# A change to a kernel

A Trainium2 kernel in Tile. Each change is traced through the code before it is run; then its result is given, and at the end why.

## The inputs

From the reference program:

~~~python
D_MODEL = 1024
BATCH = 1
SEQ = 1024
DEPTH = 1
HEAD_DIM = 64
A_Q_HEADS = 8
A_KV_HEADS = 2
B_HEADS = 8
D_MIX = (A_Q_HEADS + B_HEADS) * HEAD_DIM
A_Q_W = A_Q_HEADS * HEAD_DIM
A_KV_W = A_KV_HEADS * HEAD_DIM
B_W = B_HEADS * HEAD_DIM
D_IN = A_Q_W + 2 * A_KV_W + 3 * B_W
WINDOW = 128
BLOCK = 128
ROT_DIMS = HEAD_DIM // 4
ROPE_THETA = 500000.0
GRID_W = 64
NA_ROWS_MAX = 8
NA_COLS = 16
N_EXPERTS = 32
TOP_K = 4
D_FF = 1024
SWIGLU_LIMIT = 7.0
SWIGLU_ALPHA = 1.702
MOE_BLOCK = 128
EPS = 1e-5
NEG = -1e30
kernel_name = "hybrid_swa_natten_moe_adaln"
_first_inputs = setup_inputs
_narrow_inputs = setup_inputs
_drawn_inputs = setup_inputs
def setup_inputs(seed: int = 0) -> dict:
    key = jax.random.key(seed)
    ks = jax.random.split(key, 20)
    f32 = jnp.float32
    nrm = lambda k, shape, sc: jax.random.normal(k, shape, f32) * sc
    return {
        "x": nrm(ks[0], (BATCH, SEQ, D_MODEL), 1.0),
        "c": nrm(ks[1], (BATCH, D_MODEL), 1.0),
        "w_ada": nrm(ks[2], (DEPTH, D_MODEL, 6 * D_MODEL), D_MODEL ** -0.5),
        "b_ada": nrm(ks[3], (DEPTH, 6 * D_MODEL), 0.02),
        "w_in": nrm(ks[4], (DEPTH, D_MODEL, D_IN), D_MODEL ** -0.5),
        "sink": nrm(ks[5], (DEPTH, A_Q_HEADS), 1.0),
        "rpb": nrm(ks[6], (DEPTH, B_HEADS, 2 * NA_ROWS_MAX - 1, 2 * NA_COLS - 1), 0.5),
        "g_out_a": 1.0 + nrm(ks[7], (DEPTH, A_Q_W), 0.02),
        "g_out_b": 1.0 + nrm(ks[8], (DEPTH, B_W), 0.02),
        "w_out": nrm(ks[9], (DEPTH, D_MIX, D_MODEL), D_MIX ** -0.5),
        "w_router": nrm(ks[10], (DEPTH, D_MODEL, N_EXPERTS), D_MODEL ** -0.5),
        "b_router": nrm(ks[11], (DEPTH, N_EXPERTS), 0.01),
        "w_gate_up": nrm(ks[12], (DEPTH, N_EXPERTS, D_MODEL, 2 * D_FF), D_MODEL ** -0.5),
        "b_gate_up": nrm(ks[13], (DEPTH, N_EXPERTS, 2 * D_FF), 0.01),
        "w_down": nrm(ks[14], (DEPTH, N_EXPERTS, D_FF, D_MODEL), D_FF ** -0.5),
        "b_down": nrm(ks[15], (DEPTH, N_EXPERTS, D_MODEL), 0.01),
        "g_final": 1.0 + nrm(ks[16], (D_MODEL,), 0.02),
    }
def setup_inputs(seed=0):
    import zlib
    import numpy as np
    out = dict(_first_inputs(seed))
    spreads = {}
    factors = {}
    for name, (base, spread) in spreads.items():
        noise = np.random.default_rng([zlib.crc32(name.encode()), seed]).standard_normal(out[name].shape)
        drawn = base * np.exp(spread * noise) if base else spread * noise
        out[name] = __import__('jax').numpy.asarray(drawn.astype(out[name].dtype))
    for name, factor in factors.items():
        out[name] = (out[name] * factor).astype(out[name].dtype)
    return out
def setup_inputs(seed=0):
    out = dict(_narrow_inputs(seed))
    wider = {'sink': 6.69,
     'g_out_a': 3.14,
     'g_out_b': 3.15,
     'b_gate_up': 12.0,
     'b_down': 12.0,
     'g_final': 3.26}
    for name, times in wider.items():
        mean = out[name].mean()
        out[name] = (mean + times * (out[name] - mean)).astype(out[name].dtype)
    return out
def setup_inputs(seed=0):
    import zlib
    import numpy as np
    out = dict(_drawn_inputs(seed))
    spreads = {}
    factors = {}
    for name, (base, spread) in spreads.items():
        noise = np.random.default_rng([zlib.crc32(name.encode()), seed]).standard_normal(out[name].shape)
        drawn = base * np.exp(spread * noise) if base else spread * noise
        out[name] = __import__('jax').numpy.asarray(drawn.astype(out[name].dtype))
    for name, factor in factors.items():
        out[name] = (out[name] * factor).astype(out[name].dtype)
    return out
~~~

## The kernel

This version passes the check below. Parts that the changes do not touch are left out, as marked.

~~~python
import numpy as np
import concourse.bass as bass
from concourse import mybir
F32 = mybir.dt.float32
F32R = mybir.dt.float32r
I32 = mybir.dt.int32
U32 = mybir.dt.uint32
AF = mybir.ActivationFunctionType
ALU = mybir.AluOpType
AX = mybir.AxisListType
PSUM = bass.MemoryType.PSUM
DRAM = bass.MemoryType.DRAM
D = 1024
S = 1024
NT = 8
KD = 8
E = 32
FF = 1024
EPS = 1e-5
NEG = -1e30
# ... lines 21 to 29 stand in the diff
    pos = np.arange(S, dtype=np.float32)
    inv = (np.float32(500000.0) ** (-np.arange(0, 16, 2, dtype=np.float32) / np.float32(16.0))).astype(np.float32)
    ang = (pos[:, None] * inv[None, :]).astype(np.float32)
    cos, sin = np.cos(ang).astype(np.float32), np.sin(ang).astype(np.float32)
    rope = np.concatenate([cos, cos, -sin, sin], axis=1).astype(np.float32)
    c["rope"] = np.ascontiguousarray(rope.reshape(NT, 128, 32).transpose(1, 0, 2))
    qi = np.arange(128)[:, None]
    kj = np.arange(384)[None, :]
    c["mask_a"] = np.where(np.abs(kj - 128 - qi) <= 128, 0.0, NEG).astype(np.float32)
    col = np.arange(64)
    cs = np.clip(col - 8, 0, 48)
    ok = (col[None, :] >= cs[:, None]) & (col[None, :] < cs[:, None] + 16)
    mc = np.where(ok, 0.0, NEG).astype(np.float32)
    c["mask_c"] = np.concatenate([mc, mc], axis=0)
    m9 = np.zeros((128, 9, 64), np.float32)
    m9[:64, 8] = NEG
    m9[64:, 0] = NEG
    c["mask_i"] = m9
    c["lower"] = (np.arange(128)[:, None] < np.arange(128)[None, :]).astype(np.float32)
    c["iota_e"] = np.tile(np.arange(32, dtype=np.float32), (128, 1))
    c["iota_p"] = np.arange(128, dtype=np.float32)[:, None].copy()
# ... lines 51 to 57 stand in the diff
    def __init__(self, tc, nc, args, dbg=None):
        self.tc, self.nc = tc, nc
        self.dbg = dbg or {}
        self.__dict__.update(args)
        self.scat = []
    def mm3(self, ps, lh, ll, rh, rl, start, stop):
        mm = self.nc.tensor.matmul
        mm(ps, lh, rh, start=start, stop=False)
        mm(ps, ll, rh, start=False, stop=False)
        mm(ps, lh, rl, start=False, stop=stop)
    def split(self, hi, lo, src, eng_lo=None):
        nc = self.nc
        nc.scalar.activation(hi, src, AF.Copy)
        (eng_lo or nc.vector).tensor_tensor(lo, src, hi.bitcast(F32), op=ALU.subtract)
    def run(self):
        tc, nc = self.tc, self.nc
        with tc.tile_pool(name="dr", bufs=1, space=DRAM) as dr, tc.tile_pool(name="cp", bufs=1) as cp:
            self.d_q = dr.tile([512, S], F32, name="d_q")
            self.d_k = dr.tile([512, S], F32, name="d_k")
            self.d_v = dr.tile([S, 512], F32, name="d_v")
            self.d_b = dr.tile([120, 64 * 128], F32, name="d_b")
            self.d_mod = dr.tile([1, 4096], F32, name="d_mod")
            self.d_x2 = dr.tile([S, D], F32, name="d_x2")
            self.d_h2 = dr.tile([ROWS, D], F32, name="d_h2")
            self.d_y = dr.tile([ROWS, D], F32, name="d_y")
            self.d_l = dr.tile([E * PITCH, 2], I32, name="d_l")
            self.d_it = dr.tile([128, 2], I32, name="d_it")
            self.idt = cp.tile([128, 128], F32, name="idt")
            nc.sync.dma_start(self.idt, self.ident)
            self.eps = cp.tile([128, 1], F32, name="eps")
            nc.vector.memset(self.eps, EPS)
            self.ones = cp.tile([128, 128], F32, name="ones")
            nc.vector.memset(self.ones, 1.0)
            self.ord_i = cp.tile([1, 32], I32, name="ord_i")
            self.n_i = cp.tile([1, 1], I32, name="n_i")
            ap = tc.alloc_tile_pool(name="ap", bufs=1, side="right")
            self.oA = [ap.tile([128, S], F32, name=f"oA{k}") for k in range(4)]
            self.proj_and_a()
            with tc.tile_pool(name="op", bufs=1, reuse_waits="tile") as op:
                self.oh = op.tile([128, KD, S], F32R, name="oh")
                self.ol = op.tile([128, KD, S], F32R, name="ol")
                self.sq = op.tile([128, 2, S], F32, name="sq")
                self.attention_b(op)
                ap.release()
                if self.dbg.get("stop") != "pre":
                    self.out_proj()
            if self.dbg.get("stop") == "pre":
# ... lines 105 to 108 left out
    def proj_and_a(self):
        tc, nc = self.tc, self.nc
        V, A, P, T = nc.vector, nc.scalar, nc.gpsimd, nc.tensor
        with (
            tc.tile_pool(name="hp", bufs=1) as hp,
            tc.tile_pool(name="ps", bufs=2, space=PSUM) as ps,
        ):
            self.ps = ps
            hh = hp.tile([128, KD, S], F32R, name="hh")
            hl = hp.tile([128, KD, S], F32R, name="hl")
# ... lines 119 to 121 left out
            with tc.tile_pool(name="xp", bufs=1) as xp:
# ... lines 123 to 126 left out
                xt = []
                for i in range(NT):
                    t = xp.tile([128, D], F32, name="xt", bufs=8)
# ... lines 130 to 150 left out
                acc = xp.tile([128, 2048], F32, name="acc")
# ... lines 152 to 164 left out
                for half in range(2):
                    for k in range(KD):
                        pt = ps.tile([128, 512], F32, name="pt")
# ... lines 168 to 175 left out
            with tc.tile_pool(name="pp", bufs=1) as pp:
# ... lines 177 to 186 left out
                kh = pp.tile([128, 2, S], F32R, name="kh")
# ... lines 188 to 192 left out
                wh, wl = self.w_chunk(512)
                for i in range(NT):
# ... lines 195 to 202 left out
                    pt = ps.tile([128, 512], F32, name="pt")
# ... lines 204 to 209 left out
                for g in range(2):
                    wh, wl = self.w_chunk(256 * g)
# ... lines 212 to 214 left out
                for n in range(2):
                    wh, wl = self.w_chunk(1792 + 256 * n)
                    for i in range(NT):
                        p = ps.tile([128, 512], F32, name="pm")
                        self.t_form(p[:, :256], i, wh, wl, slice(0, 256))
                        st = pp.tile([128, 512], F32, name="st", bufs=3)
                        A.activation(st[:, :256], p[:, :256], AF.Copy)
                        nc.sync.dma_start(self.d_v[i * 128:(i + 1) * 128, n * 256:(n + 1) * 256], st[:, :256])
                for n in range(2):
                    for d, c0, sc in ((self.d_q, 768, 0.125), (self.d_k, 1280, 1.0)):
                        wh, wl = self.w_chunk(c0 + 256 * n)
                        for f in range(2):
                            for t in range(2):
                                p = ps.tile([128, 512], F32, name="pm")
                                fs, ts = slice(f * 128, f * 128 + 128), slice(t * 512, t * 512 + 512)
                                for k in range(KD):
                                    self.mm3(p, wh[:, k, fs], wl[:, k, fs], hh[:, k, ts], hl[:, k, ts], k == 0, k == 7)
                                st = pp.tile([128, 512], F32, name="st", bufs=3)
# ... lines 233 to 235 left out
    def w_chunk(self, c0):
        nc, pp = self.nc, self.pp
        lo = pp.tile([128, KD, 256], F32R, name="wlo", bufs=2)
        hi = pp.tile([128, KD, 256], F32R, name="whi", bufs=2)
        for kk in range(2):
            ks = slice(4 * kk, 4 * kk + 4)
            raw = pp.tile([128, 4, 256], F32, name="wraw", bufs=2)
# ... lines 243 to 250 left out
    def rope_op(self, t, i):
        P = self.nc.gpsimd
# ... lines 253 to 260 left out
    def q_tile(self, i, wh, wl):
# ... lines 262 to 267 left out
        pt = ps.tile([128, 512], F32, name="pt")
# ... lines 269 to 273 left out
        for u in range(2):
            src = ptv[64 * u:64 * u + 64]
# ... lines 276 to 278 left out
    def att_a(self, i, g, q):
        nc, pp, ps = self.nc, self.pp, self.ps
        V, A, T = nc.vector, nc.scalar, nc.tensor
        kh, kl, vh, vl = self.kA
# ... lines 283 to 307 left out
        for n in range(nk):
            pt = ps.tile([128, 512], F32, name="pt")
# ... lines 310 to 317 left out
        ts = slice(i * 128, (i + 1) * 128)
# ... lines 319 to 321 left out
    def ada_rest(self, ccol):
        nc, pp, ps = self.nc, self.pp, self.ps
        V = nc.vector
        brow = pp.tile([1, 1024], F32, name="brow", bufs=1)
        for n in range(4):
            c0 = 2048 + 1024 * n
            acc = pp.tile([128, 1024], F32, name="aacc", bufs=1)
# ... lines 329 to 362 left out
    def attention_b(self, op):
        tc, nc = self.tc, self.nc
        V, A, P, T = nc.vector, nc.scalar, nc.gpsimd, nc.tensor
        with (
            tc.tile_pool(name="bp", bufs=2, reuse_waits="tile") as bp,
            tc.tile_pool(name="pb", bufs=2, space=PSUM) as pb,
        ):
# ... lines 370 to 377 left out
            pt = pb.tile([128, 512], F32, name="ptb")
# ... lines 379 to 384 left out
            for i in range(NT):
                raw = bp.tile([128, 512], F32, name="vBr")
                nc.sync.dma_start(raw, self.d_v[i * 128:(i + 1) * 128, :])
                self.split(vh[:, i, :], vl[:, i, :], raw, P)
            for h in range(8):
                te = bp.tile([128, 14, 64], F32, name="te")
                for u in range(2):
                    src = bass.AP(tensor=self.d_b.tensor, offset=self.d_b.offset + (h * 15 + 1 - u) * 8192 + 63,
# ... lines 393 to 407 left out
                kh = bp.tile([128, S], F32R, name="kBh")
                kl = bp.tile([128, S], F32R, name="kBl")
                self.split(kh, kl, kr)
                for i in range(NT):
                    if i < 2:
                        k0, w, b = 0, 512, te[:, 6 - 2 * i:14 - 2 * i, :]
                    elif i < 6:
                        k0, w, b = 128 * (i - 2), 576, ti
                    else:
                        s0 = 2 if i == 6 else 0
                        k0, w, b = 512, 512, te[:, s0:s0 + 8, :]
# ... lines 419 to 421 left out
    def att_b(self, bp, pb, h, i, q, kh, kl, vh, vl, k0, w, bias, o2):
        nc = self.nc
        V, A, T = nc.vector, nc.scalar, nc.tensor
        ts = slice(i * 128, (i + 1) * 128)
# ... lines 426 to 441 left out
        pt = pb.tile([128, 512], F32, name="ptb")
# ... lines 443 to 447 left out
        if nk == 5:
            pt = pb.tile([128, 512], F32, name="ptb")
# ... lines 450 to 458 left out
        A.activation(o2[64 * u:64 * u + 64, ts], o[:64, 0:128], AF.Copy)
    def out_proj(self):
        tc, nc = self.tc, self.nc
        V, A, P, T = nc.vector, nc.scalar, nc.gpsimd, nc.tensor
        idt, ones = self.idt, self.ones
        with (
            tc.tile_pool(name="qp", bufs=1, reuse_waits="tile") as qp,
            tc.tile_pool(name="pq", bufs=1, space=PSUM) as pq,
        ):
            bc = {}
            for n, nm in enumerate(("gate_m", "shift_f", "scale_f")):
                bc[nm] = qp.tile([128, D], F32, name=nm)
                nc.sync.dma_start(bc[nm], self.d_mod[0:1, 1024 * n:1024 * n + 1024].to_broadcast([128, 1024]))
            V.tensor_scalar(bc["scale_f"], bc["scale_f"], 1.0, None, op0=ALU.add)
            wr = qp.tile([128, KD, 32], F32, name="wr")
# ... lines 474 to 476 left out
            bd = qp.tile([32, D], F32, name="bd")
            nc.sync.dma_start(bd, self.b_down[0])
            lo32 = qp.tile([128, 128], F32, name="lo32")
            nc.sync.dma_start(lo32, self.lower)
            ie = qp.tile([128, 32], F32, name="ie")
            nc.sync.dma_start(ie, self.iota_e)
            ip = qp.tile([128, 1], F32, name="ip")
            nc.sync.dma_start(ip, self.iota_p)
            cap = qp.tile([128, 32], F32, name="cap")
            nc.sync.dma_start(cap, self.caps)
            nc.sync.dma_start(self.d_l, self.lst0)
# ... lines 488 to 495 stand in the diff
                raw = qp.tile([128, D], F32, name="wor", bufs=2)
                nc.sync.dma_start(raw, self.w_out[0, k * 128:(k + 1) * 128, :])
                self.split(wh[:, k, :], wl[:, k, :], raw, P if k % 2 else V)
            sqr = qp.tile([128, 2, NT], F32, name="sqr")
            ps2 = pq.tile([128, 512], F32, name="pt", bufs=2)
            psv = ps2[:, 0:32].rearrange("p (a i t) -> p a i t", a=2, t=2)
            for a in range(2):
                for i in range(NT):
                    T.matmul(psv[:, a, i, :], self.sq[:, a, i * 128:(i + 1) * 128], ones[:, 0:2], start=True, stop=True)
            A.activation(sqr, psv[:, :, :, 0], AF.Sqrt, bias=self.eps, scale=1.0 / 512)
# ... lines 506 to 508 left out
            for i in range(NT):
                ts = slice(i * 128, (i + 1) * 128)
                xt = qp.tile([128, D], F32, name="xt", bufs=2)
                nc.sync.dma_start(xt, self.x[0, ts, :])
                ya = qp.tile([128, D], F32, name="ya", bufs=2)
                for m in range(2):
                    cs = slice(512 * m, 512 * m + 512)
                    pp = [pq.tile([128, 512], F32, name="pab", bufs=4) for _ in range(2)]
                    for a in range(2):
                        for k in range(4):
                            self.mm3(pp[a], self.oh[:, 4 * a + k, ts], self.ol[:, 4 * a + k, ts], wh[:, 4 * a + k, cs], wl[:, 4 * a + k, cs],
                                     k == 0, k == 3)
                    A.activation(ya[:, cs], pp[0], AF.Copy, scale=sqr[:, 0, i:i + 1])
                    V.scalar_tensor_tensor(ya[:, cs], pp[1], sqr[:, 1, i:i + 1], ya[:, cs], op0=ALU.mult, op1=ALU.add)
                P.tensor_tensor(ya, ya, bc["gate_m"], op=ALU.mult)
# ... lines 524 to 532 left out
                ht = qp.tile([128, KD, 128], F32, name="ht", bufs=2)
                for m in range(2):
                    pt = pq.tile([128, 512], F32, name="pt", bufs=2)
# ... lines 536 to 546 left out
    def route(self, qp, pr, i, macc, lo32, ie, ip, bd, pq):
        nc = self.nc
        V, A, P, T = nc.vector, nc.scalar, nc.gpsimd, nc.tensor
# ... lines 550 to 568 left out
        V.tensor_reduce(mk, oh.rearrange("p j e -> p e j"), axis=AX.X, op=ALU.add)
# ... lines 570 to 572 left out
        V.tensor_tensor(rk, oh, pr[:, None, 192:224].to_broadcast([128, 4, 32]), op=ALU.mult)
        V.tensor_reduce(w[:, 4, :], rk, axis=AX.X, op=ALU.add)
        pi = qp.tile([128, 4], I32, name="pi", bufs=2)
        V.scalar_tensor_tensor(pi, ixf, float(PITCH), w[:, 4, :], op0=ALU.mult, op1=ALU.add)
        V.tensor_tensor(macc, macc, mk, op=ALU.add)
        pair = qp.tile([128, 4, 2], I32, name="pair", bufs=2)
        V.tensor_scalar(pair[:, :, 0], ip.to_broadcast([128, 4]), float(128 * i), None, op0=ALU.add)
        V.tensor_copy(pair.bitcast(F32)[:, :, 1], gt)
        for j in range(4):
            s = nc.gpsimd.indirect_dma_start(out=self.d_l, out_offset=bass.IndirectOffsetOnAxis(ap=pi[:, j:j + 1], axis=0),
                                             in_=pair[:, j, :], in_offset=None)
            for o in self.scat:
                self.tc.declare_no_dep(s.ins, o.ins, reason="other rows of the lists")
            self.scat.append(s)
        V.tensor_tensor(oh, oh, gt[:, :, None].to_broadcast([128, 4, 32]), op=ALU.mult)
        gd = qp.tile([128, 32], F32, name="gd", bufs=2)
        V.tensor_reduce(gd, oh.rearrange("p j e -> p e j"), axis=AX.X, op=ALU.add)
        T.transpose(pr[:32, 256:384], gd, self.idt)
        gT = qp.tile([32, 128], F32, name="gT", bufs=2)
        V.tensor_copy(gT, pr[:32, 256:384])
        yi = qp.tile([128, D], F32, name="yi", bufs=2)
        for m in range(2):
            pb = pq.tile([128, 512], F32, name="pab", bufs=4)
            T.matmul(pb, gT, bd[:, 512 * m:512 * m + 512], start=True, stop=True)
            A.activation(yi[:, 512 * m:512 * m + 512], pb, AF.Copy)
        nc.sync.dma_start(self.d_y[i * 128:(i + 1) * 128, :], yi)
    def rank(self, qp, pq, macc, ie, ip, cap):
        nc = self.nc
        V, A, P, T = nc.vector, nc.scalar, nc.gpsimd, nc.tensor
        pc = pq.tile([128, 512], F32, name="pr", bufs=2)
        T.matmul(pc[:, 0:32], self.ones, macc, start=True, stop=True)
        T.matmul(pc[:32, 32:34], macc, self.ones[:, 0:2], start=True, stop=True)
        w = qp.tile([128, 12, 32], F32, name="rw")
        col = qp.tile([32, 4], F32, name="rcol")
        V.tensor_scalar(w[:, 0, :], ie, -1.0, 31.0, op0=ALU.mult, op1=ALU.add)
        V.scalar_tensor_tensor(w[:32, 1, :], pc[:32, 0:32], 32.0, w[:32, 0, :], op0=ALU.mult, op1=ALU.add)
        V.tensor_scalar(col[:, 0:1], ip[:32], -1.0, 31.0, op0=ALU.mult, op1=ALU.add)
        V.scalar_tensor_tensor(col[:, 1:2], pc[:32, 32:33], 32.0, col[:, 0:1], op0=ALU.mult, op1=ALU.add)
        V.tensor_scalar(w[:32, 2, :], w[:32, 1, :], col[:, 1:2], None, op0=ALU.is_gt)
        V.tensor_reduce(col[:, 2:3], w[:32, 2, :], axis=AX.X, op=ALU.add)
        V.tensor_scalar(w[:32, 3, :], ie[:32], col[:, 2:3], None, op0=ALU.is_equal)
        V.tensor_copy(col[:, 3:4], pc[:32, 32:33])
        T.matmul(pc[:, 64:96], ip[:32].to_broadcast([32, 128]), w[:32, 3, :], start=True, stop=True)
        V.tensor_copy(self.ord_i, pc[0:1, 64:96])
        T.matmul(pc[:, 96:128], col[:, 3:4].to_broadcast([32, 128]), w[:32, 3, :], start=True, stop=True)
# ... lines 618 to 621 left out
        V.tensor_tensor(w[:, 6, :], cnt, cap, op=ALU.subtract)
        th = qp.tile([128, 8], F32, name="thr")
        V.tensor_scalar(th, ie[:, 0:8], 128.0, None, op0=ALU.mult)
        g8 = qp.tile([128, 32, 8], F32, name="g8")
        V.tensor_tensor(g8, w[:, 6, :, None].to_broadcast([128, 32, 8]), th[:, None, :].to_broadcast([128, 32, 8]),
                        op=ALU.is_gt)
        nb = w[:, 7, :]
        V.tensor_reduce(nb, g8, axis=AX.X, op=ALU.add)
        V.tensor_reduce(th[:, 0:1], nb, axis=AX.X, op=ALU.add)
        V.tensor_copy(self.n_i, th[0:1, 0:1])
        T.transpose(pc[:32, 128:256], nb, self.idt)
# ... lines 633 to 637 left out
        st = w[:, 8, :]
        V.tensor_copy(st, pc[:, 256:288])
        V.tensor_tensor(w[:, 9, :], st, nb, op=ALU.add)
        V.tensor_scalar(w[:, 9, :], w[:, 9, :], ip, None, op0=ALU.is_gt)
        V.tensor_scalar(w[:, 10, :], st, ip, None, op0=ALU.is_le)
        V.tensor_tensor(w[:, 9, :], w[:, 9, :], w[:, 10, :], op=ALU.mult)
        it = qp.tile([128, 2], F32, name="itf")
        V.tensor_tensor(w[:, 10, :], w[:, 9, :], order, op=ALU.mult)
        V.tensor_reduce(it[:, 0:1], w[:, 10, :], axis=AX.X, op=ALU.add)
        V.tensor_scalar(w[:, 11, :], st, ip, None, op0=ALU.subtract)
        V.scalar_tensor_tensor(w[:, 11, :], w[:, 11, :], -128.0, cap, op0=ALU.mult, op1=ALU.add)
        V.tensor_tensor(w[:, 11, :], w[:, 11, :], w[:, 9, :], op=ALU.mult)
        V.tensor_reduce(it[:, 1:2], w[:, 11, :], axis=AX.X, op=ALU.add)
# ... lines 651 to 695 stand in the diff
                n, kind, c, kh = seq[m]
                e = reg(n)
                t = wp.tile([128, 4, 512], F32, name="wr", bufs=RAW)
                rows = slice(512 * kh, 512 * kh + 512)
                if kind == "g":
                    w = self.w_gate_up[0]
                    for u in range(2):
                        nc.sync.dma_start(
                            t[:, :, 256 * u:256 * u + 256],
                            w[bass.ds(e, 1), rows, 1024 * u + 256 * c:1024 * u + 256 * c + 256]
                            .rearrange("a (k p) n -> p (a k) n", p=128))
                else:
                    w = self.w_down[0]
                    nc.sync.dma_start(t, w[bass.ds(e, 1), rows, 512 * c:512 * c + 512]
# ... lines 710 to 812 stand in the diff
        with (
            tc.tile_pool(name="rp", bufs=1) as rp,
            tc.tile_pool(name="pr", bufs=1, space=PSUM) as pr,
        ):
            end = nc.values_load(self.n_i[0:1, 0:1], min_val=0, max_val=MAXITEMS)
            with tc.For_i(0, end, 1) as i:
                it = rp.tile([1, 2], I32, name="it")
                nc.sync.dma_start(it, self.d_it[bass.ds(i, 1), :])
                e = nc.sync.value_load(it[0:1, 0:1], min_val=0, max_val=E - 1)
                off = nc.sync.value_load(it[0:1, 1:2], min_val=0, max_val=PITCH - 128)
                ls = rp.tile([128, 2], I32, name="ls")
                lv = self.d_l.rearrange("(e s) t -> e s t", e=E)
                nc.sync.dma_start(ls, lv[bass.ds(e, 1), bass.ds(off, 128), :].rearrange("a s t -> (a s) t"))
                bias = rp.tile([128, 2048], F32, name="bias")
                nc.sync.dma_start(bias[0:1, :], self.b_gate_up[0][bass.ds(e, 1), :])
                P.partition_broadcast(bias, bias[0:1, :])
                x = rp.tile([128, D], F32, name="x")
                P.indirect_dma_start(out=x, out_offset=None, in_=self.d_h2,
                                     in_offset=bass.IndirectOffsetOnAxis(ap=ls[:, 0:1], axis=0))
                h = rp.tile([128, FF], F32, name="h")
                def transposed(src):
                    t = rp.tile([128, KD, 128], F32, name="t", bufs=2)
                    for m in range(2):
                        pt = pr.tile([128, 512], F32, name="pt", bufs=2)
                        for k in range(4):
                            T.transpose(pt[:, k * 128:(k + 1) * 128], src[:, (4 * m + k) * 128:(4 * m + k + 1) * 128],
                                        self.idt)
                        V.tensor_copy(t[:, 4 * m:4 * m + 4, :], pt.rearrange("p (k t) -> p k t", k=4))
                    return t
                xt = transposed(x)
                for f in range(4):
                    w = rp.tile([128, KD, 512], F32, name="w", bufs=2)
                    for u in range(2):
                        c0 = 1024 * u + 256 * f
                        nc.sync.dma_start(w[:, :, 256 * u:256 * u + 256],
                                          self.w_gate_up[0][bass.ds(e, 1), :, c0:c0 + 256]
                                          .rearrange("a (k p) n -> p (a k) n", p=128))
                    p = pr.tile([128, 512], F32, name="p", bufs=2)
                    for k in range(KD):
                        T.matmul(p, xt[:, k, :], w[:, k, :], start=k == 0, stop=k == KD - 1)
                    g = rp.tile([128, 512], F32, name="g", bufs=2)
                    V.tensor_tensor(g.rearrange("p (u n) -> p u n", u=2), p.rearrange("p (u n) -> p u n", u=2),
                                    bias.rearrange("p (u n) -> p u n", u=2)[:, :, 256 * f:256 * f + 256], op=ALU.add)
# ... lines 856 to 858 left out
                    A.activation(sg, g[:, 0:256], AF.Sigmoid, scale=ALPHA)
                    V.tensor_tensor(sg, sg, g[:, 0:256], op=ALU.mult)
                    V.scalar_tensor_tensor(h[:, 256 * f:256 * f + 256], g[:, 256:512], 1.0, sg, op0=ALU.add, op1=ALU.mult)
                ht = transposed(h)
                y = rp.tile([128, D], F32, name="y")
                for c in range(2):
                    w = rp.tile([128, KD, 512], F32, name="w", bufs=2)
                    nc.sync.dma_start(w, self.w_down[0][bass.ds(e, 1), :, 512 * c:512 * c + 512]
                                      .rearrange("a (k p) n -> p (a k) n", p=128))
                    p = pr.tile([128, 512], F32, name="p", bufs=2)
                    for k in range(KD):
                        T.matmul(p, ht[:, k, :], w[:, k, :], start=k == 0, stop=k == KD - 1)
                    A.activation(y[:, 512 * c:512 * c + 512], p, AF.Copy, scale=ls.bitcast(F32)[:, 1:2])
                P.indirect_dma_start(out=self.d_y, out_offset=bass.IndirectOffsetOnAxis(ap=ls[:, 0:1], axis=0),
                                     in_=y, in_offset=None, compute_op=ALU.add)
    def finish(self):
        tc, nc = self.tc, self.nc
        V, A, P, T = nc.vector, nc.scalar, nc.gpsimd, nc.tensor
        with tc.tile_pool(name="fp", bufs=1, reuse_waits="tile") as fp:
            gf = fp.tile([128, D], F32, name="gf")
            nc.sync.dma_start(gf, self.d_mod[0:1, 3072:4096].to_broadcast([128, 1024]))
            gn = fp.tile([128, D], F32, name="gn")
            nc.sync.dma_start(gn, self.g_final.to_broadcast([128, 1024]))
            for i in range(NT):
                ts = slice(i * 128, (i + 1) * 128)
                x2 = fp.tile([128, D], F32, name="x2", bufs=8)
                nc.sync.dma_start(x2, self.d_x2[ts, :])
                y = fp.tile([128, D], F32, name="yf", bufs=4)
                nc.sync.dma_start(y, self.d_y[ts, :])
                V.tensor_tensor(y, y, gf, op=ALU.mult)
                P.tensor_tensor(x2, x2, y, op=ALU.add)
                ss = fp.tile([128, 2], F32, name="ssf", bufs=4)
                A.activation(y, x2, AF.Square, accum_out=ss[:, 0:1])
                A.activation(ss[:, 1:2], ss[:, 0:1], AF.Sqrt, bias=self.eps, scale=1.0 / D)
                V.reciprocal(ss[:, 1:2], ss[:, 1:2])
                V.scalar_tensor_tensor(y, x2, ss[:, 1:2], gn, op0=ALU.mult, op1=ALU.mult)
                nc.sync.dma_start(self.out[0, ts, :], y)
_INS = ['x', 'c', 'w_ada', 'b_ada', 'w_in', 'sink', 'rpb', 'g_out_a', 'g_out_b', 'w_out', 'w_router', 'b_router',
        'w_gate_up', 'b_gate_up', 'w_down', 'b_down', 'g_final']
def kernel(**inputs):
    import concourse.bacc as bacc
# ... lines 900 to 903 left out
    for name in _INS:
        a = np.ascontiguousarray(inputs[name])
# ... lines 906 to 908 left out
    for name, a in arrays.items():
        args[name[3:]] = nc.dram_tensor(name, a.shape, mybir.dt.from_np(a.dtype), kind="ExternalInput").ap()
    args["out"] = nc.dram_tensor("out", (1, S, D), F32, kind="ExternalOutput").ap()
# ... lines 912 to 915 left out
~~~

## The check

Each version is built for the chip and then run in the instruction-level simulator with its race detector on. The run must end, and the outputs must be finite and agree with the reference within bounds. A version can fail by a data race, a semaphore race, a deadlock, NaN or inf, wrong values, a read of memory that it has not written, or a refusal by the build. The simulator fills memory that was never written with NaN and refuses most reads of bytes that still belong to an earlier tile. Tile gives a tile its slot at its first write; tiles of one tag take their slots in the order in which the code first writes them, while other ready work may be reordered; a deadlock over slots is found when the kernel is built.

## Change 1, to the kernel above

~~~diff
--- before.py
+++ after.py
@@ -21,9 +21,44 @@
 LIM = 7.0
 ALPHA = 1.702
 PITCH = 1152
-ROWS = 1152
+ROWS = S + PITCH
 MAXITEMS = 64
-PLAN = [640, 512, 512, 384, 384] + [256] * 5 + [128] * 22
+PLAN = [576, 512, 448, 320, 320, 256, 256, 256, 192, 192] + [128] * 8 + [64] * 14
+def visits():
+    v = []
+    for r, cap in enumerate(PLAN):
+        off = 0
+        while off < cap:
+            end = min(cap, off + 512)
+            blocks = []
+            while off < end:
+                n = 128 if end - off >= 128 else 64
+                blocks.append((off, n))
+                off += n
+            v.append(("H" if len(blocks) > 1 else "L", r, blocks))
+    return v
+def merged(vis):
+    cost = lambda n: sum(2.75 if b[1] == 128 else 1.85 for b in vis[n][2])
+    streams = []
+    for st in "HL":
+        q = []
+        for n, v in enumerate(vis):
+            if v[0] == st:
+                q += [(n, "g", f, kh) for f in range(4) for kh in range(2)]
+                q += [(n, "d", c, kh) for c, kh in
+                      ([(0, 0), (0, 1), (1, 0), (1, 1)] if st == "H" else [(0, 0), (1, 0), (0, 1), (1, 1)])]
+        streams.append(q)
+    hq, lq = streams
+    out, pe = [], 0.0
+    rate = (len(hq) + len(lq)) / sum(cost(p[0]) for p in hq + lq)
+    i = j = 0
+    while i < len(hq) or j < len(lq):
+        heavy = j >= len(lq) or (i < len(hq) and len(out) >= pe * rate)
+        p = hq[i] if heavy else lq[j]
+        i, j = i + heavy, j + (not heavy)
+        out.append(p)
+        pe += cost(p[0])
+    return out
 def constants():
     c = {}
     c["ident"] = np.eye(128, dtype=np.float32)
@@ -51,7 +86,7 @@
     caps = np.array(PLAN, np.float32)
     c["caps"] = np.tile(caps, (128, 1)).astype(np.float32)
     dummy = np.zeros((E * PITCH, 2), np.int32)
-    dummy[:, 0] = S + np.arange(E * PITCH) % 128
+    dummy[:, 0] = S + np.arange(E * PITCH) % PITCH
     c["lst0"] = dummy
     return c
 class Kernel:
@@ -488,8 +523,9 @@
             zero = qp.tile([128, 128], F32, name="zero")
             P.memset(zero, 0.0)
             for d in (self.d_h2, self.d_y):
-                nc.sync.dma_start(d[S:ROWS].rearrange("p (a b) -> p a b", b=128),
-                                  zero[:, None, :].to_broadcast([128, 8, 128]))
+                for r in range(S, ROWS, 128):
+                    nc.sync.dma_start(d[r:r + 128].rearrange("p (a b) -> p a b", b=128),
+                                      zero[:, None, :].to_broadcast([128, 8, 128]))
             wl = qp.tile([128, KD, D], F32R, name="wol")
             wh = qp.tile([128, KD, D], F32R, name="woh")
             for k in range(KD):
@@ -651,45 +687,27 @@
         iti = qp.tile([128, 2], I32, name="iti")
         V.tensor_copy(iti, it)
         nc.sync.dma_start(self.d_it, iti)
-    def visits(self):
-        v = []
-        for r, cap in enumerate(PLAN):
-            off = 0
-            while off < cap:
-                blocks = []
-                while off < cap and len(blocks) < 3:
-                    blocks.append((off, 128))
-                    off += 128
-                v.append((r, blocks))
-        heavy = [u for u in v if len(u[1]) > 1]
-        light = [u for u in v if len(u[1]) == 1]
-        out = []
-        for n, u in enumerate(heavy):
-            out.append(u)
-            a, b = n * len(light) // len(heavy), (n + 1) * len(light) // len(heavy)
-            out += light[a:b]
-        return out
     def experts(self):
         tc, nc = self.tc, self.nc
         V, A, P, T = nc.vector, nc.scalar, nc.gpsimd, nc.tensor
-        vis = self.visits()
+        RAW, HOT, LOOK = 4, 3, 2
+        vis = visits()
+        seq = merged(vis)
+        M = len(seq)
+        nxt, prev = {}, {}
+        for st in "HL":
+            mine = [n for n, v in enumerate(vis) if v[0] == st]
+            for x, y in zip(mine, mine[1:]):
+                nxt[x], prev[y] = y, x
+        regs, raw, cooked, lists, blk = {}, {}, {}, {}, {}
+        lv = self.d_l.rearrange("(e s) t -> e s t", e=E)
         with (
             tc.tile_pool(name="wp", bufs=1, reuse_waits="tile") as wp,
             tc.tile_pool(name="pw", bufs=1, space=PSUM) as pw,
         ):
-            self.wp, self.pw = wp, pw
-            RAW, HI = 6, 3
-            seq = []
-            for n, (r, blocks) in enumerate(vis):
-                seq += [(n, "g", f, kh) for f in range(4) for kh in range(2)]
-                if len(blocks) == 1:
-                    seq += [(n, "d", c, kh) for kh in range(2) for c in range(2)]
-                else:
-                    seq += [(n, "d", c, kh) for c in range(2) for kh in range(2)]
-            regs, raw, cooked, blk = {}, {}, {}, {}
             def reg(n):
                 if n not in regs:
-                    r = vis[n][0]
+                    r = vis[n][1]
                     regs[n] = nc.sync.value_load(self.ord_i[0:1, r:r + 1], min_val=0, max_val=E - 1)
                 return regs[n]
             def load(m):
@@ -710,103 +728,169 @@
                                       .rearrange("a (k p) n -> p (a k) n", p=128))
                 raw[m] = t
             def cook(m):
-                lo = wp.tile([128, 4, 512], F32R, name="wl", bufs=HI)
-                hi = wp.tile([128, 4, 512], F32R, name="wh", bufs=HI)
-                self.split(hi, lo, raw.pop(m), P if m % 4 == 3 else V)
+                lo = wp.tile([128, 4, 512], F32R, name="wl", bufs=HOT)
+                hi = wp.tile([128, 4, 512], F32R, name="wh", bufs=HOT)
+                self.split(hi, lo, raw.pop(m), P if m % 3 == 2 else V)
                 cooked[m] = (hi, lo)
-            def prep(n):
-                r, blocks = vis[n]
+            def get_lists(n):
+                st, r, blocks = vis[n]
                 e = reg(n)
-                bs = []
-                brow = wp.tile([1, 2048], F32, name="brow", bufs=1)
-                nc.sync.dma_start(brow, self.b_gate_up[0][bass.ds(e, 1), :])
-                bias = wp.tile([128, 2048], F32, name="bias", bufs=2)
-                P.partition_broadcast(bias, brow)
-                lv = self.d_l.rearrange("(e s) t -> e s t", e=E)
+                ls = []
                 for off, nt in blocks:
-                    ls = wp.tile([128, 2], I32, name="ls", bufs=8)
-                    nc.sync.dma_start(ls, lv[bass.ds(e, 1), off:off + 128, :].rearrange("a s t -> (a s) t"))
-                    xg = wp.tile([128, D], F32, name="xg", bufs=2)
-                    P.indirect_dma_start(out=xg, out_offset=None, in_=self.d_h2,
-                                         in_offset=bass.IndirectOffsetOnAxis(ap=ls[:, 0:1], axis=0))
-                    bs.append(dict(ls=ls, xg=xg, bias=bias))
-                blk[n] = bs
+                    t = wp.tile([128, 2], I32, name="ls" + st, bufs=12 if st == "H" else 4)
+                    for p0 in range(0, 128, nt):
+                        nc.sync.dma_start(t[p0:p0 + nt], lv[bass.ds(e, 1), off:off + nt, :].rearrange("a s t -> (a s) t"))
+                    ls.append(t)
+                lists[n] = ls
+            def get_bias(n):
+                st = vis[n][0]
+                bias = wp.tile([128, 2048], F32, name="bias" + st, bufs=1)
+                nc.sync.dma_start(bias[0:1, :], self.b_gate_up[0][bass.ds(reg(n), 1), :])
+                P.partition_broadcast(bias, bias[0:1, :])
+                for b in blk[n]:
+                    b["bias"] = bias
+            def get_rows(n, j):
+                st, r, blocks = vis[n]
+                off, nt = blocks[j]
+                ls = lists[n][j]
+                xg = wp.tile([128, D], F32, name="xg", bufs=2)
+                P.indirect_dma_start(out=xg[:nt], out_offset=None, in_=self.d_h2,
+                                     in_offset=bass.IndirectOffsetOnAxis(ap=ls[:nt, 0:1], axis=0))
+                blk.setdefault(n, []).append(dict(st=st, nt=nt, ls=ls, xg=xg))
+            def turn(src, dst, nt, k0):
+                n = src.shape[1] // 128
+                hi, lo = dst
+                step = 512 // nt
+                for m in range(0, n, step):
+                    c = min(step, n - m)
+                    pt = pw.tile([128, 512], F32, name="pt", bufs=2)
+                    for k in range(c):
+                        T.transpose(pt[:, k * nt:(k + 1) * nt], src[:, (m + k) * 128:(m + k + 1) * 128],
+                                    self.idt[:nt, :nt])
+                    self.split(hi[:, k0 + m:k0 + m + c, :], lo[:, k0 + m:k0 + m + c, :],
+                               pt[:, :c * nt].rearrange("p (k t) -> p k t", k=c))
+            def parts(name, b):
+                st = b["st"]
+                bufs = 4 if st == "H" else 2 if name == "x" else 1
+                if b["nt"] == 128:
+                    t = wp.tile([128, 2, KD, 128], F32R, name=name + "f", tag=name + st, bufs=bufs)
+                    return t, (t[:, 0], t[:, 1])
+                t = wp.tile([128, KD, 128], F32R, name=name + "s", tag=name + st, bufs=bufs)
+                return t, (t[:, :, 0:64], t[:, :, 64:128])
             def xform(b):
-                xh = wp.tile([128, KD, 128], F32R, name="xh", bufs=4)
-                xl = wp.tile([128, KD, 128], F32R, name="xl", bufs=4)
-                for m in range(2):
-                    pt = pw.tile([128, 512], F32, name="pt", bufs=2)
-                    for k in range(4):
-                        T.transpose(pt[:, k * 128:(k + 1) * 128], b["xg"][:, (4 * m + k) * 128:(4 * m + k + 1) * 128],
-                                    self.idt)
-                    self.split(xh[:, 4 * m:4 * m + 4, :], xl[:, 4 * m:4 * m + 4, :],
-                               pt.rearrange("p (k t) -> p k t", k=4))
-                b["x"] = (xh, xl)
-                b["h"] = (wp.tile([128, KD, 128], F32R, name="hh", bufs=4),
-                          wp.tile([128, KD, 128], F32R, name="hl", bufs=4))
+                b["xt"], b["x"] = parts("x", b)
+                turn(b["xg"][:b["nt"]], b["x"], b["nt"], 0)
             def glu(b, p, f):
-                t = wp.tile([128, 512], F32, name="t", bufs=2)
-                a = wp.tile([128, 256], F32, name="a", bufs=2)
+                nt = b["nt"]
+                t = wp.tile([128, 512], F32, name="t", bufs=2)[:nt]
+                a = wp.tile([128, 256], F32, name="a", bufs=2)[:nt]
                 bv = b["bias"].rearrange("p (u n) -> p u n", u=2)[:, :, 256 * f:256 * f + 256]
-                V.tensor_tensor(t.rearrange("p (u n) -> p u n", u=2), p.rearrange("p (u n) -> p u n", u=2), bv, op=ALU.add)
+                t2 = t.rearrange("p (u n) -> p u n", u=2)
+                V.tensor_tensor(t2, p[128 - nt:128].rearrange("p (u n) -> p u n", u=2), bv[128 - nt:128], op=ALU.add)
+                if nt == 64:
+                    V.tensor_tensor(t, p[0:64], t, op=ALU.add)
                 V.tensor_scalar(t[:, 0:256], t[:, 0:256], LIM, None, op0=ALU.min)
                 V.tensor_scalar(t[:, 256:512], t[:, 256:512], LIM, -LIM, op0=ALU.min, op1=ALU.max)
                 A.activation(a, t[:, 0:256], AF.Sigmoid, scale=ALPHA)
                 V.tensor_tensor(a, a, t[:, 0:256], op=ALU.mult)
                 V.scalar_tensor_tensor(a, t[:, 256:512], 1.0, a, op0=ALU.add, op1=ALU.mult)
-                pt = pw.tile([128, 512], F32, name="pt", bufs=2)
-                for u in range(2):
-                    T.transpose(pt[:, u * 128:(u + 1) * 128], a[:, u * 128:(u + 1) * 128], self.idt)
-                hh, hl = b["h"]
-                self.split(hh[:, 2 * f:2 * f + 2, :], hl[:, 2 * f:2 * f + 2, :],
-                           pt[:, 0:256].rearrange("p (k t) -> p k t", k=2))
+                if "h" not in b:
+                    b["ht"], b["h"] = parts("h", b)
+                turn(a, b["h"], nt, 2 * f)
+            def leave(b, p, c):
+                nt = b["nt"]
+                if "y" not in b:
+                    b["y"] = wp.tile([128, D], F32, name="y", bufs=2)
+                y = b["y"][:nt, 512 * c:512 * c + 512]
+                g = b["ls"].bitcast(F32)[:, 1:2]
+                A.activation(y, p[128 - nt:128], AF.Copy, scale=g[128 - nt:128])
+                if nt == 64:
+                    V.scalar_tensor_tensor(y, p[0:64], g[0:64], y, op0=ALU.mult, op1=ALU.add)
+                b["left"] = b.get("left", 0) + 1
+                if b["left"] == 2:
+                    s = P.indirect_dma_start(
+                        out=self.d_y, out_offset=bass.IndirectOffsetOnAxis(ap=b["ls"][:nt, 0:1], axis=0),
+                        in_=b["y"][:nt], in_offset=None, compute_op=ALU.add)
+                    mine = b["mates"]
+                    for o in mine:
+                        tc.declare_no_dep(s.ins, o.ins, reason="other rows")
+                    mine.append(s)
             def mm(m):
                 n, kind, c, kh = seq[m]
+                st = vis[n][0]
                 hi, lo = cooked.pop(m)
+                mm = T.matmul
                 for b in blk[n]:
-                    lh, ll = b["x"] if kind == "g" else b["h"]
                     if kh == 0:
-                        b["p", kind, c] = pw.tile([128, 512], F32, name="acc", bufs=6)
+                        b["p", kind, c] = pw.tile([128, 512], F32, name="acc" + st, bufs=4 if st == "H" else 2)
                     p = b["p", kind, c]
-                    for k in range(4):
-                        kk = 4 * kh + k
-                        self.mm3(p, lh[:, kk, :], ll[:, kk, :], hi[:, k, :], lo[:, k, :], kk == 0, kk == 7)
+                    if b["nt"] == 128:
+                        lh, ll = b["x"] if kind == "g" else b["h"]
+                        for k in range(4):
+                            kk = 4 * kh + k
+                            self.mm3(p, lh[:, kk, :], ll[:, kk, :], hi[:, k, :], lo[:, k, :], kk == 0, kk == 7)
+                    else:
+                        w = b["xt"] if kind == "g" else b["ht"]
+                        for k in range(4):
+                            kk = 4 * kh + k
+                            if kk < 7:
+                                mm(p, w[:, kk, :], hi[:, k, :], start=kk == 0, stop=False)
+                            mm(p[0:64], w[:, kk, 0:64], lo[:, k, :], start=False, stop=False)
+                            if kk == 7:
+                                mm(p, w[:, kk, :], hi[:, k, :], start=False, stop=True)
                     if kh == 1:
-                        if kind == "g":
-                            glu(b, p, c)
-                        else:
-                            if "y" not in b:
-                                b["y"] = wp.tile([128, D], F32, name="y", bufs=2)
-                            A.activation(b["y"][:, 512 * c:512 * c + 512], p, AF.Copy,
-                                         scale=b["ls"].bitcast(F32)[:, 1:2])
-                            if c == 1:
-                                P.indirect_dma_start(
-                                    out=self.d_y, out_offset=bass.IndirectOffsetOnAxis(ap=b["ls"][:, 0:1], axis=0),
-                                    in_=b["y"], in_offset=None, compute_op=ALU.add)
-            M = len(seq)
-            LOOK = 2
-            prep(0)
-            for m in range(min(RAW, M)):
+                        (glu if kind == "g" else leave)(b, p, c)
+            first = [min(n for n, v in enumerate(vis) if v[0] == st) for st in "HL"]
+            todo = {}
+            for n in first:
+                get_lists(n)
+            for m in range(RAW):
                 load(m)
-            for b in blk[0]:
-                xform(b)
-            for m in range(min(LOOK, M)):
+            nl = RAW
+            for n in first:
+                for j in range(len(vis[n][2])):
+                    get_rows(n, j)
+                    xform(blk[n][j])
+                get_bias(n)
+                mates = []
+                for b in blk[n]:
+                    b["mates"] = mates
+                if n in nxt:
+                    get_lists(nxt[n])
+            for m in range(LOOK):
                 cook(m)
-            nl = min(RAW, M)
             for m in range(M):
                 n, kind, c, kh = seq[m]
                 if m + LOOK < M:
                     cook(m + LOOK)
-                if kind == "g" and c == 1 and kh == 0 and n + 1 < len(vis):
-                    prep(n + 1)
-                if kind == "d" and n + 1 < len(vis):
-                    first = [q for q in range(m, -1, -1) if seq[q][1] == "g"][0] + 1
-                    if m - first < len(blk[n + 1]):
-                        xform(blk[n + 1][m - first])
                 mm(m)
                 if nl < M:
                     load(nl)
                     nl += 1
+                if n in nxt:
+                    q = nxt[n]
+                    nb = len(vis[q][2])
+                    at = todo.setdefault(n, 0)
+                    if kind == "g" and c == 3 and kh == 0:
+                        if q in nxt:
+                            get_lists(nxt[q])
+                        get_rows(q, 0)
+                    if kind == "d":
+                        if at == 0:
+                            get_bias_at = q
+                        if at < nb:
+                            if at + 1 < nb:
+                                get_rows(q, at + 1)
+                            xform(blk[q][at])
+                        if at == 3:
+                            for j in range(4, nb):
+                                get_rows(q, j)
+                                xform(blk[q][j])
+                            get_bias(q)
+                            mates = []
+                            for b in blk[q]:
+                                b["mates"] = mates
+                        todo[n] = at + 1
     def rest(self):
         tc, nc = self.tc, self.nc
         V, A, P, T = nc.vector, nc.scalar, nc.gpsimd, nc.tensor
~~~

### Trace

1. The hunks in order.
   - Constants: `ROWS = S + PITCH` (2176), a new `PLAN`, and module functions `visits()` and `merged()`.
   - `dummy[:, 0]` now runs modulo `PITCH`.
   - The zero fill of `d_h2` and `d_y` becomes a loop over 128-row pieces.
   - `experts`: RAW 4, HOT 3, LOOK 2. Two streams, H (several blocks) and L (one block), have tags `lsH/lsL`, `biasH/biasL`, `xH/xL`, `hH/hL`, `accH` (4), `accL` (2). They share `wr`, `wl`, `wh`, `xg` (2), `t`, `a`, `y` (2), `pt` (2).
   - 64-row blocks keep hi and lo side by side in one stationary tile. `turn`, `parts`, `glu`, `leave` and `mm` are rewritten, and the main loop prefetches per stream.

2. Plan and pads. `PLAN` has 10 + 8 + 14 = 32 entries. The fill loop covers 1024..2176 in 9 pieces. The largest pad row is 1024 + 1151 = 2175 < 2176, and the 1152 pads of one expert are distinct, so blocks of one visit never share a row. In `rest`, cap 64 gives at most 8 items, the last at offset 960, under `PITCH - 128`. This closes on `np.arange(E * PITCH) % PITCH`.

3. Visits. Cap 576 gives one H visit of four 128 blocks and one L visit of 64. 512 gives 4 blocks; 448 gives 3 x 128 + 64; 320 gives three blocks; 256 and 192 give two. That makes 10 H visits and 23 L visits, 396 pieces.

4. SBUF bytes per partition, small tiles rounded to 32.
   - wr 32768, wl and wh 49152, ls 16 x 32 = 512, bias 16384, xg 8192.
   - xH 32768, xL 16384, hH 32768, hL 8192, t 4096, a 2048, y 8192.
   - The sum is 211456. `cp` adds 512 + 32 + 512 + 128 + 32 = 1216, giving 212672. The Trainium skill (SBUF) gives about 208 KiB usable, about 212,800, so only about 150 bytes remain. PSUM: 4 + 2 + 2 = 8 banks. It fits on these numbers, narrowly.

5. Does the 64-row product add up? `mm(p, w[:, kk, :], hi...)` puts xh·wh in rows 0..63 and xl·wh in 64..127; `mm(p[0:64], ..., lo...)` adds xh·wl. The start matmul covers all 128 partitions, so every `has_written` bit is reset before the half matmuls, and the full matmul comes last at kk = 7. `glu` adds p[64:128] and bias[64:128], both starting at partition 64, then p[0:64]. Each VectorE instruction has one PSUM input. `g[64:128]` is written because `for p0 in range(0, 128, nt)` loads the list twice. Closed.

6. Can `xg` with 2 slots jam? `get_rows(q, at + 1)` precedes `xform(blk[q][at])` in the code. If H and L each hold a slot, the new gather waits for an xform that needs nothing from it. That xform is other ready work and may go first. No cycle here. `lsH` holds at most 4 + 4 + 4 = 12, `lsL` three of 4.

7. Weights: `cook(m + LOOK)` before `mm(m)` keeps m, m+1, m+2 in three `wh/wl` slots. A slot returns only when every block of its piece has been multiplied. So a piece whose matmul is blocked keeps one of only three slots, shared by both streams.

8. How long does a `y` tile live? In `leave`, `b["y"] = wp.tile([128, D], F32, name="y", bufs=2)` is first written at c = 0, and the scatter that frees it is issued at `if b["left"] == 2`, after c = 1. The H order of down pieces is (0,0), (0,1), (1,0), (1,1). At H piece 9, (0,1), four blocks ask for `y`: b0 and b1 get the two slots, b2 and b3 wait. b0 and b1 can release only after H piece 11, (1,1). Is H piece 11 reachable? With nothing between 9 and 11, b0's c = 1 matmuls could be reordered forward, so the pieces between decide it.

9. Run `merged()` by hand. Costs per piece: H visits sum to 72.5, L visits to 49.75; 12 x 122.25 = 1467, so rate = 396/1467 = 0.26994. Let d = pe·rate − len(out); heavy is chosen when d <= 0. An 11-cost H piece adds 1.9693; a 1.85 L piece takes off 0.5006; a 2.75 L piece takes off 0.2577.
   - H0, H1, H2 are each followed by 4 L pieces; this uses the first L visit (64 rows), d = −0.0995.
   - After H3: 8 L pieces (d −0.192); H4: 7 (−0.026); H5: 8 (−0.118); H6: 8 (−0.210); H7: 7 (−0.044); H8: 8 (−0.136). That is 46 pieces of the 128-row L visits: three whole visits and indices 0..9 of the fourth.
   - After H9: 8 pieces; after H10: 7 pieces; then H11.

10. The eight L pieces after H9 are indices 10 and 11 of the fourth 128-row L visit, then indices 0..5 of the next one. L down order is (0,0), (1,0), (0,1), (1,1), so indices 8 and 9 have taken both `accL` slots. Indices 10 and 11 call `leave` for c = 0 and c = 1. The first of these needs a new `y`, but both slots belong to H b0 and b1, and b2 and b3 precede it in first-write order. The L activation out of `accL` cannot run for c = 0. The c = 1 write goes to the same ungranted `y`. Both `accL` slots stay held.

11. Next L visit, index 0: `b["p", kind, c] = pw.tile(..., name="acc" + st, ...)` needs an `accL` slot and gets none. Its matmul stays blocked and its `wh/wl` pair stays held. Indices 1 and 2 are blocked too: index 1 uses the same accumulator, and index 2 needs a later one. Those three pieces fill HOT = 3. Index 3 and everything behind it, H10 and H11 included, cannot be cooked, since `wh` is first written in code order.

12. The cycle is closed: `y` of b0 waits for H11; H11 waits for a `wh` slot; that slot waits for the next L visit's `accL`; `accL` waits for the L `leave`; that waits for `y`. Could reordering break it? Every link is a slot first write or a true data dependence. H11's weights lie behind at least three uncookable or unmultiplied L pieces. None opens.

13. Remaining places. Bias is replaced only after the last g piece, `hL` with one slot is rewritten only after the previous d pieces, and scatters within a visit touch distinct rows. How the builder keeps `d_y` history after `declare_no_dep` is not shown; it would matter later than the slot cycle.

14. Weighing: the space sum is tight but fits, the 64-row arithmetic holds, and the pads are distinct. The slot cycle over `y`, `accL` and `wh` arises in the first H visit and does not depend on timing. The forecast is a deadlock over slots, found when the kernel is built.

Verdict before the run: it deadlocks (chance of passing: 5 in 100).

### Result

The version deadlocked.

~~~text
DeadlockException: Deadlock detected!
Tile y_10125 (needed by I-10126, InstActivation from kernel.py::806) is waiting for a slot of tag 'y' (without tag= or offset=, a tile's tag is its name) of pool 'wp' (bufs=2); all of that tag's slots are held by y_10097, y_10111.
Tile xg_10472 (needed by I-10475, InstDMACopy from kernel.py::757) is waiting for a slot of tag 'xg' (without tag= or offset=, a tile's tag is its name) of pool 'wp' (bufs=2); all of that tag's slots are held by xg_10144, xg_10423.
Tile accL_10214 (needed by I-10215, InstMatmult from kernel.py::100) is waiting for a slot of tag 'accL' (without tag= or offset=, a tile's tag is its name) of pool 'pw' (bufs=2); all of that tag's slots are held by accL_10031, accL_10065.
Tile wh_10231 (needed by I-10232, InstActivation from kernel.py::105) is waiting for a slot of tag 'wh' (without tag= or offset=, a tile's tag is its name) of pool 'wp' (bufs=3); all of that tag's slots are held by wh_10164, wh_10185, wh_10211.
Tile wr_10311 (needed by I-10312, InstDMACopy from kernel.py::721) is waiting for a slot of tag 'wr' (without tag= or offset=, a tile's tag is its name) of pool 'wp' (bufs=4); all of that tag's slots are held by wr_10204, wr_10227, wr_10260, wr_10280.
If the tiles on a line above must be live at the same time, raise bufs= for their tag or give some of them another tag.
  line 996, in kernel: with tile.TileContext(nc) as tc:
~~~

## Trying a fix

Steps 8 to 12 found this fault. `y_10097` and `y_10111` hold both `y` slots, so `y_10125` waits. `accL_10214` waits behind two unread `accL` tiles, `wh_10231` behind three `wh` slots, and `wr_10311` behind four `wr`. The gather for `xg_10472` waits in the same jam.

~~~diff
--- before.py
+++ after.py
@@ -772,5 +772,5 @@
             def parts(name, b):
                 st = b["st"]
-                bufs = 4 if st == "H" else 2 if name == "x" else 1
+                bufs = 4 if st == "H" else 1
                 if b["nt"] == 128:
                     t = wp.tile([128, 2, KD, 128], F32R, name=name + "f", tag=name + st, bufs=bufs)
@@ -801,5 +801,6 @@
                 nt = b["nt"]
                 if "y" not in b:
-                    b["y"] = wp.tile([128, D], F32, name="y", bufs=2)
+                    heavy = b["st"] == "H"
+                    b["y"] = wp.tile([128, D], F32, name="y", tag="y" if heavy else "biasL", bufs=4 if heavy else 1)
                 y = b["y"][:nt, 512 * c:512 * c + 512]
                 g = b["ls"].bitcast(F32)[:, 1:2]
~~~

Four `y` slots cover the four blocks of an H visit. An L output takes the `biasL` slot, idle from the last `glu` until `get_bias(q)`, which follows the scatter. One `xL` slot suffices, because the next `xform` follows all g pieces. The 8192 bytes added to `y` are those taken from `xL`, so the total and its small margin stay the same. No slot cycle is visible now. The `d_y` ordering after `declare_no_dep` remains a risk that the deadlock may have hidden. Chance of passing: 62 in 100.

The patched version failed with a data race.

~~~text
RaceCondition: Single-core race (core 0)
READ(d_y_67) without proper synchronization with prior op WRITE(d_y_67) that updates DMASW3_49 to 224, but this READ only waited on DMASW3_49 >= 208. Both are SDMA packets (numbered per (queue, engine) ring, over the whole run, in the order their producers registered them): prior is packet #107 on SWDGE queue 0 (qPoolDynamic) engine 1; current is packet #108 on SWDGE queue 0 (qPoolDynamic) engine 7: different SDMA engines of one queue, and nothing but a waited semaphore orders packets across engines. Remedy: wait the earlier DMA's semaphore before issuing the later one, or keep every packet of [cut]
[cut]
~~~

### A second try, on top of the first

The first try's cause held: the slot cycle is gone, and a race it hid now shows. Packet #108 on engine 7 reads `d_y_67`; packet #107 on engine 1 writes it and brings `DMASW3_49` to 224, but the reader waited only for 208. Engines of one queue are not ordered. The report is cut after the remedy, so the two instructions are unnamed. Accumulating scatters read and write `d_y`. `tc.declare_no_dep(s.ins, o.ins, reason="other rows")`, added by the change, covers blocks of one visit, whose rows differ. Another visit reuses tokens and pad rows. Likely each scatter is tracked only against the latest one, so deleting that edge also deletes the transitive order behind the previous visit. The repair must restore a complete chain; the earlier passing `experts` had it, with no such declaration.

~~~diff
--- before.py
+++ after.py
@@ -810,11 +810,7 @@
                 b["left"] = b.get("left", 0) + 1
                 if b["left"] == 2:
-                    s = P.indirect_dma_start(
+                    P.indirect_dma_start(
                         out=self.d_y, out_offset=bass.IndirectOffsetOnAxis(ap=b["ls"][:nt, 0:1], axis=0),
                         in_=b["y"][:nt], in_offset=None, compute_op=ALU.add)
-                    mine = b["mates"]
-                    for o in mine:
-                        tc.declare_no_dep(s.ins, o.ins, reason="other rows")
-                    mine.append(s)
             def mm(m):
                 n, kind, c, kh = seq[m]
@@ -854,7 +850,4 @@
                     xform(blk[n][j])
                 get_bias(n)
-                mates = []
-                for b in blk[n]:
-                    b["mates"] = mates
                 if n in nxt:
                     get_lists(nxt[n])
@@ -889,7 +882,4 @@
                                 xform(blk[q][j])
                             get_bias(q)
-                            mates = []
-                            for b in blk[q]:
-                                b["mates"] = mates
                         todo[n] = at + 1
     def rest(self):
~~~

Every scatter into `d_y` now keeps its dependence on the one before, as in the version that passed, so each accumulate waits for the previous data to land. No slot or byte count changes, and a scatter waits only for earlier ones in code order, so no new slot cycle follows. What remains open is a value fault in the 64-row blocks or another race that this one hid. Chance of passing: 84 in 100.

The patched version passed the check.

The run confirms that both faults are gone for the check; the patched version was not run on a chip. The patch cures the race with more order than needed: it gives up the overlap that the change allowed between scatters of one visit, whose rows differ. The try argued that no new slot cycle follows because a scatter waits only for earlier ones in code order. That alone does not rule one out, since a slot may wait for a reader that stands later in the code, as `y` did; the build of the patched version settles it. That the builder tracks only the latest scatter is not proven. If it does, the declarations in `route`, between scatters into `d_l` after the `lst0` fill, deserve the same look.

## Why change 1 failed

A slot returns only after the tile's last reader, and tiles of one tag take slots in code order. Before the change a visit had at most three blocks, and no other visit's pieces stood between its c = 0 and c = 1 pieces, so the block waiting for `y` could be served by the next two pieces.

The second fault has its own rule: an accumulating DMA reads its destination and writes it later, so two that may share rows need a wait on completion between them, and neither one queue nor disjoint rows inside one visit supplies it across visits. Leaving out an edge is safe only where each accumulate still comes, directly or through other waits, after the completion of every earlier one that may share its rows. Before the change `experts` declared no dependence away.

On a chip. The build stops while the instructions are being ordered, so no program exists and nothing reaches a chip.

The trace in hindsight. Steps 8 to 12 decided the first fault, and the piece order of step 9 closes the cycle. Step 6: "If H and L each hold a slot" and "No cycle here" hold for `xg` alone; its line in the message is likely a consequence of the stall.

Recounted: rate 396/1467 = 0.26994, H piece +1.9693, L pieces −0.5006 and −0.2577; the 46 pieces and the split 10, 11, then 0 to 5 hold.

Step 4's narrow total fits: the patched version keeps the same total and builds. Step 13 left the `d_y` history after `declare_no_dep` open, "later than the slot cycle": the second run met a race there, and the patched version, without the declaration, passed.

To carry over. When two streams of work are interleaved over shared tags, check each tile that stays live from one piece to a later one of its own stream: count the blocks that want it against `bufs`, and see whether the other stream's pieces in between need the same tag. Where a dependence is declared away, check that order against all earlier writers of the same rows remains.
